# A change to a kernel

A Trainium2 kernel in Tile. Each change is traced through the code before it is run; then its result is given, and at the end why.

## The inputs

From the reference program:

~~~python
D_MODEL = 2048
BATCH = 1
SEQ = 256
DEPTH = 2
HEAD_DIM = 128
MIX_WIDTH = 2048
Q_BLOCK = 128
ROPE_THETA = 10000.0
EPS = 1e-6
MASKED = -1e30
FORCED = 1e9
NSA_HEADS = 8
NSA_KV_GROUPS = 2
NSA_CMP_LEN = 32
NSA_CMP_STRIDE = 16
NSA_CMP_HIDDEN = 256
NSA_SEL_LEN = 64
NSA_SEL_TOPN = 16
NSA_WINDOW = 512
DIFF_HEADS = 4
DIFF_QK_DIM = 64
DIFF_V_DIM = 128
DSA_HEADS = 12
DSA_KV_HEADS = 4
IDX_HEADS = 16
IDX_DIM = 64
DSA_TOPK_MAX = 256
MEM_HEADS = 4
MEM_LEN = 256
EVEN_SPLITS = (
    NSA_HEADS * HEAD_DIM,
    6 * NSA_KV_GROUPS * HEAD_DIM,
    NSA_HEADS * 3,
    NSA_HEADS * HEAD_DIM,
    DIFF_HEADS * 2 * DIFF_QK_DIM,
    DIFF_HEADS * 2 * DIFF_QK_DIM,
    DIFF_HEADS * DIFF_V_DIM,
    DIFF_HEADS * DIFF_V_DIM,
    MEM_HEADS * HEAD_DIM,
    MEM_HEADS * HEAD_DIM,
)
EVEN_IN = sum(EVEN_SPLITS)
ODD_IN = sum(ODD_SPLITS)
N_GROUPS = 4
GROUP_WIDTH = D_MODEL // N_GROUPS
HEAD_DIM_2 = 64
N_HEADS = GROUP_WIDTH // HEAD_DIM_2
RET_CHUNK = 128
HGRN_CHUNK = 32
def setup_inputs(seed=0):
    out = dict(first_inputs(seed))
    for name, value in second_inputs(seed + 1).items():
        if name != "x":
            out[name + "_2"] = value
    return out
def setup_inputs(seed=0):
    import zlib
    import numpy as np
    out = dict(_drawn_inputs(seed))
    spreads = {}
    factors = {'mem_norm_gain': 8.0,
     'mem_qk_gain': 6.76,
     'nsa_qk_gain': 4.892,
     'diff_qk_gain': 2.739,
     'diff_lambda': 3.585,
     'diff_subln_gain': 3.161,
     'dsa_qk_gain': 7.308,
     'mlstm_conv_b_2': 17.848,
     'mlstm_i_bias_2': 8.0,
     'rwkv_k_k_2': 64.0,
     'rwkv_ln_b_2': 13.369,
     'norm_post_mix_2': 2.727,
     'norm_post_ffn_2': 3.017,
     'hgrn_lb_logits_2': 4.503,
     'hgrn_norm_w_2': 4.988,
     'mlstm_norm_w_2': 7.411,
     'rwkv_w_up_2': 4.309,
     'rwkv_k_a_2': 4.41,
     'rwkv_ln_w_2': 5.288}
    for name, (base, spread) in spreads.items():
        noise = np.random.default_rng([zlib.crc32(name.encode()), seed]).standard_normal(out[name].shape)
        drawn = base * np.exp(spread * noise) if base else spread * noise
        out[name] = jnp.asarray(drawn.astype(out[name].dtype))
    for name, factor in factors.items():
        out[name] = (out[name] * factor).astype(out[name].dtype)
    return out
~~~

## The kernel

This version passes the check below. Parts that the changes do not touch are left out, as marked.

~~~python
import math
from contextlib import ExitStack, contextmanager
import numpy as np
import concourse.bacc as bacc
import concourse.bass as bass
import concourse.tile as tile
from concourse import bass_utils, mybir
FT = mybir.dt.float32
FR = mybir.dt.float32r
BF = mybir.dt.bfloat16
I32 = mybir.dt.int32
AF = mybir.ActivationFunctionType
OP = mybir.AluOpType
AX = mybir.AxisListType
PSUM = bass.MemoryType.PSUM
P = 128
T = 256
# ... lines 18 to 27 left out
class Slab:
    def __init__(self):
        self.parts, self.at, self.n = [], {}, 0
    def add(self, name, a):
        a = np.asarray(a)
        if a.shape[0] < P:
            a = np.concatenate([a, np.zeros((P - a.shape[0], a.shape[1]), a.dtype)], 0)
        self.at[name] = (self.n, a.shape[1])
        self.parts.append(a.astype(np.float32, copy=False))
        self.n += a.shape[1]
    def array(self):
        return np.ascontiguousarray(np.concatenate(self.parts, 1))
# ... lines 40 to 46 stand in the diff
    s.add("cos64", by_token(c))
    s.add("sin64", by_token(sn))
    for n, v in (("eps", EPS), ("one", 1.0), ("log1024", 10 * math.log(2.0))):
        s.add(n, np.full((P, 1), v))
    return s
def const1():
    s = Slab()
    i = np.arange(P)
    s.add("future", np.where(i[None, :] > i[:, None], BIG, 0.0))
    pos = np.arange(T)
    c, sn = rope_tables(pos, 64)
    s.add("cos128", by_token(c))
    s.add("sin128", by_token(sn))
    last = np.arange(15) * 16 + 31
    c, sn = rope_tables(last, 64)
    s.add("cosc", c)
    s.add("sinc", sn)
    seen = (last[None, :] <= pos[:, None]).astype(np.float32)
    s.add("cseen", by_token(seen))
    s.add("cbias", by_token(np.where(seen > 0, 0.0, BIG)))
    return s
def const2():
    s = Slab()
    i = np.arange(P)
    s.add("past", i[:, None] < i[None, :])
    s.add("now", i[:, None] <= i[None, :])
    s.add("later", np.where(i[:, None] > i[None, :], -BIG, 0.0))
    s.add("nstep", -((i[:, None] % 2 == 0) & (i[None, :] == i[:, None] + 1)).astype(np.float32))
    for h in (2, 4, 8, 16, 32, 64):
        b = np.repeat(np.arange(64 // h), h)
        s.add(f"low{h}", (i[:, None] // (2 * h) == b[None, :]) & (i[:, None] % (2 * h) >= h))
    for h in (1, 2, 4, 8, 16, 32, 64):
        s.add(f"same{h}", i[:, None] // h == i[None, :] // h)
    s.add("reset32", np.broadcast_to(np.arange(T) % 32 != 0, (P, T)))
    return s
def decay_table():
    lg = np.log1p(-np.exp2(-5.0 - np.arange(8, dtype=np.float32))).astype(np.float32)
# ... lines 84 to 106 stand in the diff
        self.nc.scalar.dma_start(tl, self.a[name])
        for k, (o, n) in slab.at.items():
            self.at[k] = tl[:, o : o + n]
    def scope(self, st, name, tags):
        self.lp, self.tags = st.enter_context(self.tc.tile_pool(name=name, bufs=1)), tags
    def c(self, name):
        return self.at[name]
    @contextmanager
    def using(self, **alias):
        old, self.alias = self.alias, {**self.alias, **alias}
        yield
# ... lines 118 to 120 left out
    def t(self, shape, tag, dt=FT):
        tag = self.alias.get(tag, tag)
        pool, n = (self.lp, self.tags[tag]) if tag in self.tags else (self.sp, SHARED[tag])
        return pool.tile(shape, dt, tag=tag, bufs=n, name=tag)
    def phase(self, **banks):
        self.banks, self.turn = banks, {k: 0 for k in banks}
    def bank(self, use="x"):
        use = self.alias.get(use, use)
        use = use if use in self.banks else "x"
        b = self.banks[use][self.turn[use] % len(self.banks[use])]
        self.turn[use] += 1
        return self.ps.tile([P, 512], FT, tag=f"b{b}", name=f"b{b}")
    def small(self, n, tag="small"):
        return self.t([P, 16], tag)[:, :n]
    def weights(self, src, j, n):
        nc = self.nc
        raw = self.t([P, 1024], "wraw")[:, : j * n].rearrange("p (j c) -> p j c", j=j)
        hi = self.t([P, 1024], "whi", FR)[:, : j * n].rearrange("p (j c) -> p j c", j=j)
        lo = self.t([P, 1024], "wlo", FR)[:, : j * n].rearrange("p (j c) -> p j c", j=j)
        nc.sync.dma_start(raw, src.rearrange("(j p) c -> p j c", p=P))
        nc.scalar.copy(hi, raw)
        nc.vector.tensor_sub(lo, raw, hi.bitcast(FT))
        return hi, lo
    def mm3(self, out, l, r, start, stop, **kw):
        for i, (x, y) in enumerate(((0, 0), (0, 1), (1, 0))):
            self.nc.tensor.matmul(out, l[x], r[y], start=start and i == 0, stop=stop and i == 2, **kw)
    def by_tokens(self, xg, w, c0, n):
        out = [self.bank("m") for _ in range(2)]
        j = min(16, 1 << int(math.log2(1024 // n)))
        for k in range(0, 16, j):
            wt = self.weights(w[k * P : (k + j) * P, c0 : c0 + n], j, n)
# ... lines 152 to 159 stand in the diff
        out = [self.bank("m").rearrange("p (a b) -> p a b", a=2)
               for _ in range((nb + 1) // 2)]
        j = 1024 // n
        for k in range(0, 16, j):
            wt = self.weights(w[k * P : (k + j) * P, c0 : c0 + n], j, n)
            for i in range(j):
# ... lines 166 to 172 stand in the diff
        out = self.bank("m")[:n, :T]
        wt = None
        j = 8
# ... lines 176 to 182 stand in the diff
        self.nc.scalar.copy(p, self.by_channels1(xg, w, c0, n))
        ps = self.bank()
        res = [ps[:, m * P : m * P + n] for m in range(2)]
        self.transposes(res, [p[:, m * P : m * P + P] for m in range(2)])
        return res
    def group_block(self, yg, w, k0, cb):
        ps = [self.bank("m") for _ in range(2)]
        for k in range(0, 4, 2):
            wt = self.weights(w[k0 + k * P : k0 + (k + 2) * P, cb * 512 : cb * 512 + 512], 2, 512)
# ... lines 192 to 206 left out
    def split(self, dst, src, scale=None):
        nc = self.nc
        hi, lo = dst
# ... lines 210 to 215 left out
    def transposes(self, out, srcs):
        for o, s in zip(out, srcs):
# ... lines 218 to 225 stand in the diff
                for i in range(2):
                    j = 2 * h + i
                    for m in range(2):
                        self.transposes([ps[:, i, m * P : m * P + P]], [X[g][:, m, j * P : j * P + P]])
# ... lines 230 to 237 stand in the diff
            for m in range(2):
                junk = self.t([P, 512], "tmp")
                self.nc.scalar.activation(junk, X[g][:, m], AF.Square, accum_out=ss[:, m, g : g + 1])
        return ss
    def rsqrt(self, out, v, tmp, by=None):
# ... lines 243 to 247 left out
        for _ in range(3):
# ... lines 249 to 253 left out
    def row_scale(self, ss):
        nc = self.nc
        st = self.t([P, 7, 2], "rows")
        nc.vector.tensor_reduce(st[:, 5], ss, AX.X, OP.add)
        nc.vector.tensor_scalar(st[:, 5], st[:, 5], 1.0 / D, EPS, OP.mult, OP.add)
        self.rsqrt(st[:, 0], st[:, 5], st[:, 6])
        nc.vector.tensor_scalar(st[:, 1], st[:, 0], -1.0, None, OP.mult)
        nc.vector.tensor_mul(st[:, 2], st[:, 0], st[:, 0])
        nc.vector.tensor_scalar(st[:, 3], st[:, 2], 1.0 / 128, None, OP.mult)
        nc.vector.tensor_scalar(st[:, 4], st[:, 2], 1.0 / 64, None, OP.mult)
        return {n: st[:, i] for i, n in enumerate(("r", "-r", "rr", "rr128", "rr64"))}
    def spread_rows(self, r):
        nc = self.nc
        ps = self.bank()
        for m in range(2):
            d = self.t([P, P], "diag")
            nc.vector.tensor_scalar(d, self.c("ident"), r[:, m : m + 1], None, OP.mult)
            nc.tensor.matmul(ps[:, m * P : m * P + P], self.c("ones"), d, start=True, stop=True)
        R = self.t([P, T], "R")
        nc.scalar.copy(R, ps[:, :T])
        return R
    def head_scale(self, src, nh, dh, rows=None, m=0, n=P, eps=EPS):
# ... lines 276 to 283 left out
    def gain_tables(self, tag, gain, cos, sin, dh, into=None):
        nc = self.nc
        n = cos.shape[1] // dh
        ab = self.t([P, 2, n, dh], tag) if into is None else into
        a, b = ab[:, 0], ab[:, 1]
        c3, s3 = (q.rearrange("p (m d) -> p m d", m=n) for q in (cos, sin))
        for m in range(n):
            nc.vector.tensor_mul(a[:, m], c3[:, m], gain)
            nc.vector.tensor_mul(
                b[:, m].rearrange("p (x y) -> p x y", x=2), s3[:, m].rearrange("p (x y) -> p x y", x=2),
                gain.rearrange("p (x y) -> p x y", x=2)[:, ::-1])
        return a, b
    def rope(self, dst, src, ct, st, nh, dh):
        nc = self.nc
        n = src.shape[0]
        tmp = self.t([P, 512], "tmp")[:n, : nh * dh]
# ... lines 300 to 310 left out
        ps = self.bank()[:, : n * nk]
# ... lines 312 to 329 left out
        ps = self.bank()[:, : n * nk].rearrange("p (h k t) -> p h k t", h=n, k=k)
# ... lines 331 to 340 left out
    def y_turn(self, yg, m, y, scale=None):
        ps = self.bank().rearrange("p (a b) -> p a b", a=4)
        for j in range(4):
            self.transposes([ps[:, j]], [y[:, j * P : j * P + P]])
        if scale is None or scale.shape[1] == 1:
            self.split([q[:, :, m * P : m * P + P] for q in yg], ps, scale)
        else:
            for j in range(4):
                self.split([q[:, j, m * P : m * P + P] for q in yg], ps[:, j], scale[:, j : j + 1])
    def reci(self, src, n, by=None):
        nc = self.nc
        o = self.small(n)
        nc.vector.reciprocal(o, src)
        if by is not None:
# ... lines 355 to 376 stand in the diff
                nc.vector.tensor_mul(k.rearrange("p (h d) -> p h d", h=4), ps[m].rearrange("p (h d) -> p h d", h=4),
                                     f.unsqueeze(2).to_broadcast([P, 4, 128]))
# ... lines 379 to 381 left out
            ps = self.by_tokens(mg, w, 512, 512)
            for m in range(2):
                nc.scalar.activation(v[:, m], ps[m], AF.Identity, scale=rows["r"][:, m : m + 1])
            res.append((kT, v))
        return res
    def gate_rows(self, xg, w, c0, rows):
        ps = self.by_tokens(xg, w, c0, 512)
# ... lines 389 to 392 left out
    def mem_in(self, l, xg, w, cq, cz, rows):
# ... lines 394 to 396 left out
        ps = self.by_tokens(xg, w, cq, 512)
        qT, fs = self.t([P, 4, T], "g4"), []
# ... lines 399 to 406 left out
    def mem_attention(self, proj, kv, yg):
        nc = self.nc
        qT, fs, sz = proj
# ... lines 410 to 427 left out
    def q_roped(self, ps, nh, dh, tabs, rows, m, qT):
        f = self.head_scale(ps, nh, dh, rows, m)
        q = self.t([P, 512], "tok")[:, : nh * dh]
        self.rope(q, ps, tabs[0][:, m], tabs[1][:, m], nh, dh)
        self.block_turn(qT, q, m)
        return f
    def block_turn(self, dst, src, m):
# ... lines 435 to 437 left out
        self.nc.scalar.copy(dst[:, :, m * P : m * P + P], b)
    def k_roped(self, ps, nh, dh, tabs, rows, m, kT):
# ... lines 440 to 442 left out
        kn = self.t([P, 512], "tok")[:, :n]
        nc.vector.tensor_mul(kn.rearrange("p (h d) -> p h d", h=nh), ps.rearrange("p (h d) -> p h d", h=nh),
                             f.unsqueeze(2).to_broadcast([P, nh, dh]))
# ... lines 446 to 455 stand in the diff
        for h in range(2):
            for g in range(2):
                nc.vector.tensor_add(blk[:, h * 16 : h * 16 + 16, g], tv[:, :, g, h : h + 15],
# ... lines 459 to 472 stand in the diff
        nc.vector.tensor_copy(hT[:, :, :30], b[:, :64].rearrange("p (a b) -> p a b", a=2)[:, :, :30])
        w2 = self.t([P, 2, P], "w2")
# ... lines 475 to 480 left out
        return o[:15, :256]
    def layer0(self, X, kv):
# ... lines 483 to 504 stand in the diff
                                 f.unsqueeze(2).to_broadcast([15, 2, 128]))
# ... lines 506 to 522 stand in the diff
                kt = self.t([P, 2, 2, 256], "g4")
                k, v = kt[:, 0], kt[:, 1]
                for m in range(2):
                    self.k_roped(ps[m][:, :256], 2, 128, tk[b], rows, m, k)
                    nc.scalar.activation(v[:, m], ps[m][:, 256:], AF.Identity, scale=rows["r"][:, m : m + 1])
                kT.append(k)
                vs.append(v)
# ... lines 530 to 538 left out
        wo = self.a["w_out"][0]
        yga = [self.pair("yt") for _ in range(2)]
        for gi in range(2):
# ... lines 542 to 553 left out
        for i, yg in enumerate((ygd, ygm)):
# ... lines 555 to 562 left out
        ps = self.bank()[:, :64].rearrange("p (h c) -> p h c", h=4)
# ... lines 564 to 603 left out
    def diff_in(self, xg, w, rows, tq, tk):
        nc = self.nc
        ps = self.by_tokens(xg, w, 3608, 512)
        qT = self.t([P, 4, T], "g4")
        fs = [self.q_roped(ps[m], 8, 64, tq, rows, m, qT) for m in range(2)]
        ps = self.by_tokens(xg, w, 4120, 512)
# ... lines 610 to 612 left out
        ps = self.by_tokens(xg, w, 4632, 512)
# ... lines 614 to 617 left out
    def diff(self, proj, yg):
        nc = self.nc
        qT, fs, kT, v, sz = proj
        lv = self.c("lam").rearrange("p (a b d) -> p a b d", a=2, b=2)
        pr = self.t([P, 2, 64], "lam")
# ... lines 623 to 632 left out
        for m in range(2):
# ... lines 634 to 656 left out
            for h in range(4):
                c = slice(h * P, h * P + P)
                nc.vector.scalar_tensor_tensor(y[:, c], o[:, c], f[:, h : h + 1], sz[m][:, c], OP.mult, OP.mult)
            self.y_turn(yg, m, y, g)
# ... lines 661 to 667 stand in the diff
        tab = self.t([P, 2, 2, 2, P], "g4")
        tk = self.gain_tables("", self.c("dsaq1"), self.c("cos128"), self.c("sin128"), 128, into=tab[:, 0])
        half = lambda n, m: self.c(n)[:, m * 64 : m * 64 + 64]
        with self.on_the_way():
            ps = self.turned_back(xg, w, 3584, 80)
            kiT = self.t([P, 1, T], "vc")
            ws = []
            for m in range(2):
                wi = self.small(16, "wi")
                nc.vector.tensor_scalar(wi, ps[m][:, 64:80], rows["rr"][:, m : m + 1], 1.0 / 32, OP.mult, OP.mult)
                ws.append(wi)
# ... lines 679 to 703 left out
        yg = []
        wo = self.a["w_out"][1]
        for c in range(3):
            with self.on_the_way():
                ps = self.by_tokens(xg, w, 512 * c, 512)
                qT = self.t([P, 4, T], "g4")
                fs = [self.q_roped(ps[m], 4, 128, tq, rows, m, qT) for m in range(2)]
# ... lines 711 to 742 left out
    def pick(self, m, qi, kiT, wi):
# ... lines 744 to 746 left out
        acc = self.t([P, T], "k1")[:, :nk]
        for h0 in range(0, 16, 2 * step):
            for par in range(2):
# ... lines 750 to 757 left out
                for i in range(step):
# ... lines 759 to 762 left out
                    else:
                        nc.vector.scalar_tensor_tensor(acc, s, wi[:, h : h + 1], acc, OP.mult, OP.add)
        last = acc[:, m * P : m * P + P]
        nc.vector.tensor_add(last, last, self.c("future"))
        for _ in range(8):
            mx = self.small(8)
            nc.vector.max(mx, acc)
            nc.vector.match_replace(acc, mx, acc, -3e38)
        nb = self.t([P, T], "pick", BF)[:, :nk]
        nc.vector.tensor_scalar(nb, acc, -2e38, BIG, OP.is_gt, OP.mult)
        last = nb[:, m * P : m * P + P]
        nc.vector.tensor_add(last, last, self.c("future"))
# ... lines 775 to 781 stand in the diff
        for b in range(0, n, 2):
            ps = self.bank().rearrange("p (a t) -> p a t", a=2)
            for i in range(min(2, n - b)):
                self.nc.tensor.matmul(ps[:, i], self.c("pair"), src[:, b + i], start=True, stop=True)
            res.append(ps)
        return res
    def by_tokens1(self, xg, w, c0, n):
        out = self.bank("m")[:, : 2 * n].rearrange("p (m c) -> p m c", m=2)
        j = min(16, 1 << int(math.log2(1024 // n)))
        for k in range(0, 16, j):
            wt = self.weights(w[k * P : (k + j) * P, c0 : c0 + n], j, n)
# ... lines 793 to 799 stand in the diff
    def scaled_rows(self, ps, rows, func):
        v = self.t([P, 2, T], "g2")
# ... lines 802 to 804 left out
    def turned_rows(self, dst, y):
# ... lines 806 to 809 left out
        dst(b)
    def retention(self, hf, xg, w, rows, tabs, yg):
# ... lines 812 to 822 left out
        qT, kT = qk
# ... lines 824 to 839 left out
        of = o.rearrange("p m c -> p (m c)")
# ... lines 841 to 852 left out
    def hgrn(self, l, hf, xg, w, yg):
# ... lines 854 to 860 left out
        if l:
            for i in range(2):
                kt = 2 * hf + i
                up = lb[:, 4 + kt : 5 + kt]
                nc.vector.tensor_scalar(k[:, i], k[:, i], up, 0.125, OP.mult, OP.mult)
                nc.vector.tensor_scalar(lf[:, i], lf[:, i], up, lb[:, kt : kt + 1], OP.mult, OP.add)
        else:
            nc.vector.tensor_scalar(k, k, 0.125, None, OP.mult)
        nc.vector.tensor_scalar(lf, lf, 2.0 ** -60, None, OP.max)
        q = g2()
# ... lines 871 to 877 stand in the diff
        cum = {}
        for n in (32, 128):
            cm = g2()
            for b in range(2):
                if n == 32:
                    nc.vector.tensor_tensor_scan(cm[:, b], self.c("reset32"), lf[:, b], 0.0, OP.mult, OP.add)
                else:
                    for m in range(2):
                        t = slice(m * P, m * P + P)
# ... lines 887 to 892 left out
        nc.tensor.matmul(o.rearrange("p a t -> p (a t)"), self.c("ident"), dg.rearrange("p a t -> p (a t)"),
                         start=True, stop=False, skip_group_check=True)
        for h in (128, 64, 32, 16, 8, 4, 2, 1):
# ... lines 896 to 915 left out
            vc = self.t([P, 384], "a3")[:, :T]
# ... lines 917 to 938 left out
        for i in range(2):
            kt = 2 * hf + i
            nc.vector.scalar_tensor_tensor(rs[:, i], o[:, i], self.c(f"hgrnw{l}")[:, kt : kt + 1], rs[:, i],
                                           OP.mult, OP.mult)
        nc.vector.tensor_mul(rs, rs, sg)
        self.split([y[:, 2 * hf : 2 * hf + 2] for y in yg], rs)
# ... lines 945 to 951 stand in the diff
                             start=True, stop=True)
        G = [self.t([P, 512], "g2")[:8] for _ in range(2)]
        ai, F, x, M = (G[i // 2][:, i % 2 * T : i % 2 * T + T] for i in range(4))
        nc.vector.tensor_scalar(x, gt[:, T : 2 * T], self.c(f"fb{l}")[:8], None, OP.add)
        nc.scalar.activation(M, x, AF.Abs)
        nc.scalar.activation(M, M, AF.Exp, scale=-1.0)
        nc.scalar.activation(M, M, AF.Ln, bias=self.c("one")[:8])
        nc.vector.scalar_tensor_tensor(x, x, 0.0, M, OP.min, OP.subtract)
        for m in range(2):
            t = slice(m * P, m * P + P)
# ... lines 962 to 973 left out
        at = self.t([P, 2, 2, 8], "gate")
        nc.vector.tensor_copy(at, b)
        return MX, at
    def mlstm(self, l, hf, xg, w, rows, gates, yg):
        nc = self.nc
        MX, at = gates
# ... lines 980 to 994 left out
        qT, kT = qk
# ... lines 996 to 999 left out
        for h in range(4):
# ... lines 1001 to 1004 left out
            for c0 in (0, T):
                nc.tensor.matmul(pd[:, c0 : c0 + P], self.identb, self.laterb, start=c0 == 0, stop=False,
                                 skip_group_check=True)
# ... lines 1008 to 1032 left out
        def out(b):
            for i in range(2):
                kt = 2 * hf + i
                self.split([q[:, kt] for q in yg], b[:, i], self.c(f"mlw{l}")[:, kt : kt + 1])
        self.turned_rows(out, y)
    def shifted(self, ps, dst, mu, one_mu):
        nc = self.nc
        p = self.rows_out(ps)
        for i in range(2):
# ... lines 1042 to 1048 stand in the diff
        wup, gup, vdown = lora[:, :512], lora[:, 512:1024], lora[:, 1024:].rearrange("p (b c) -> p b c", b=4)
        mu = self.c(f"mu{l}")
        nmu = self.t([P, 18], "nmu")
# ... lines 1052 to 1054 left out
        col = lambda n, i: self.c(n + str(l))[:, i : i + 1]
        r2 = lambda: self.t([P, 2, T], "r2")
        shifted = lambda c0, n, dst: self.shifted(self.by_channels(xg, w, 6160 + c0 * P, 256)[0], dst,
# ... lines 1058 to 1067 left out
        else:
# ... lines 1069 to 1071 left out
            for kt in range(4):
                nc.tensor.matmul(ps, vdown[:, kt], v[kt // 2][:, kt % 2], start=kt == 0, stop=kt == 3)
            vd = self.t([P, T], "r1")[:32]
            nc.scalar.copy(vd, ps)
            for b in range(2):
                ps = self.bank().rearrange("p (a t) -> p a t", a=2)
                sv, df = r2(), r2()
                for i in range(2):
                    kt = 2 * b + i
                    nc.tensor.matmul(ps[:, i], vup[:, kt * P : kt * P + P], vd, start=True, stop=True)
                    nc.scalar.activation(sv[:, i], ps[:, i], AF.Sigmoid, bias=col("v0", kt))
# ... lines 1083 to 1088 stand in the diff
                k, r, sg, a, g, kk, t1, bv = (r2() for _ in range(8))
            else:
                k, r, sg, a, g, kk, t1, bv = (x[:, i].rearrange("p (a t) -> p a t", a=2)
# ... lines 1092 to 1094 left out
            for dst, q, n in ((sg, slice(0, 64), "w0"), (a, slice(64, 128), "a0")):
                ps = self.bank().rearrange("p (a t) -> p a t", a=2)
                for i in range(2):
                    kt = 2 * hf + i
                    nc.tensor.matmul(ps[:, i], wup[q, kt * P : kt * P + P], lw[q, 0], start=True, stop=True)
                for i in range(2):
                    kt = 2 * hf + i
                    nc.scalar.activation(dst[:, i], ps[:, i], AF.Sigmoid, bias=col(n, kt))
            ps = self.bank().rearrange("p (a t) -> p a t", a=2)
            for i in range(2):
                kt = 2 * hf + i
# ... lines 1106 to 1108 left out
    def rwkv_half(self, l, hf, r, k, v, sg, a, g, kk, t1, bv, nka, yg):
# ... lines 1110 to 1112 left out
        col = lambda n, i: self.c(n + str(l))[:, 2 * hf + i : 2 * hf + i + 1]
# ... lines 1114 to 1160 left out
        for m in range(2):
# ... lines 1162 to 1178 left out
            nc.vector.tensor_add(it, it, self.c("ident").unsqueeze(1).to_broadcast([P, 4, P]))
# ... lines 1180 to 1198 left out
            for par in range(2):
                ps = self.bank()[:, :P].rearrange("p (i c) -> p i c", i=2)
                for i in range(2):
                    h = 2 * par + i
                    _, _, q, c = heads[h]
# ... lines 1204 to 1213 left out
            for par in range(2):
                ps = self.bank()[:, :P].rearrange("p (i c) -> p i c", i=2)
                for i in range(2):
                    h = 2 * par + i
                    _, _, q, c = heads[h]
# ... lines 1219 to 1223 left out
            if m == 0:
                ps = self.bank()[:, :P].rearrange("p (i c) -> p i c", i=2)
                for h in range(4):
                    _, i, q, c = heads[h]
# ... lines 1228 to 1233 left out
            mean, var, f, tmp = (self.small(4) for _ in range(4))
# ... lines 1235 to 1253 left out
    def last_group(self, yg, w, k0, acc, gain):
        nc = self.nc
        ss = self.t([P, 2, 4], "ss")
        for cb in range(4):
            ps = self.group_block(yg, w, k0, cb)
            pg = self.t([P, 512], "y")
            nc.sync.dma_start(pg, gain[cb * 512 : cb * 512 + 512].partition_broadcast(P))
            for m in range(2):
                x = acc[cb][m]
                nc.vector.tensor_add(x, ps[m], x)
                junk = self.t([P, 512], "tmp")
                nc.scalar.activation(junk, x, AF.Square, accum_out=ss[:, m, cb : cb + 1])
# ... lines 1266 to 1295 stand in the diff
        for hf in range(2):
            self.hgrn(l, hf, xg, w, ys[1])
        for hf in range(2):
            self.retention(hf, xg, w, rows, tabs, ys[0])
# ... lines 1300 to 1321 stand in the diff
            ps = self.by_tokens(xg, wg, g * 512, 512)
            s = [self.t([P, 512], "g2") for _ in range(2)]
            for m in range(2):
                nc.scalar.activation(s[m], ps[m], AF.Silu, scale=rows["r"][:, m : m + 1])
            ps = self.by_tokens(xg, wu, g * 512, 512)
            for m in range(2):
                nc.vector.scalar_tensor_tensor(s[m], ps[m], rows["r"][:, m : m + 1], s[m], OP.mult, OP.mult)
            if last is not None:
                self.out_group(last, wd, (g - 1) * 512, acc, g == 1)
            last = self.pair("yt")
# ... lines 1332 to 1353 stand in the diff
    s.add("subln", cols(a["diff_subln_gain"][0]))
    return s
def param2(a):
# ... lines 1357 to 1363 stand in the diff
            s.add(n + str(l), cols(f(k, l)))
        s.add(f"convw{l}", f("mlstm_conv_w", l).reshape(4, 8, P).transpose(2, 1, 0).reshape(P, 32))
        s.add(f"ib{l}", f("mlstm_i_bias", l)[:, None])
        s.add(f"fb{l}", f("mlstm_f_bias", l)[:, None])
    s.add("v01", cols(f("rwkv_v0", 0)))
    return s
def lora_arrays(a):
    res = []
    for l in range(2):
        f = lambda n: np.asarray(a[n + "_2"])
        wa = np.concatenate([f("rwkv_w_up")[l], f("rwkv_a_up")[l]], 0)
        vd = f("rwkv_v_down")[0].reshape(4, P, 32).transpose(1, 0, 2).reshape(P, P)
        res.append(np.concatenate([wa, f("rwkv_g_up")[l], vd], 1))
    return np.ascontiguousarray(np.stack(res))
def block1(e):
# ... lines 1379 to 1390 stand in the diff
        e.layer1(X, e.x_pairs(X, e.c("gain1")), kv[1])
    return X
def block2(e, X):
    nc = e.nc
    with ExitStack() as st:
        e.scope(st, "second", SECOND)
        e.load_slab(e.lp, "consts2", const2())
        e.load_slab(e.lp, "params2", e.params[1])
        e.identb = e.lp.tile([P, P], BF, name="identb2")
        nc.vector.tensor_copy(e.identb, e.c("ident"))
        e.laterb = e.lp.tile([P, P], BF, name="laterb")
        nc.vector.tensor_copy(e.laterb, e.c("later"))
        lb = e.lp.tile([P, 12], FT, name="lb")
# ... lines 1404 to 1410 left out
        nc.vector.tensor_mul(lb[:, :4], lb[:, :4], mx)
        nc.vector.tensor_mul(lb[:, 4:8], lb[:, 4:8], mx)
# ... lines 1413 to 1435 stand in the diff
        for g in range(4):
            for m in range(2):
                nc.sync.dma_start(out[m * P : m * P + P, g * 512 : g * 512 + 512], X[g][:, m])
    res = bass_utils.run_bass_kernel_spmd(
        nc, [{f"in_{k}_dram": np.ascontiguousarray(v) for k, v in arrays.items()}], core_ids=[0])
    return res.results[0]["out_0_dram"].reshape(1, T, D)
~~~

## The check

Each version is built for the chip and then run in the instruction-level simulator with its race detector on. The run must end, and the outputs must be finite and agree with the reference within bounds. A version can fail by a data race, a semaphore race, a deadlock, NaN or inf, wrong values, a read of memory that it has not written, or a refusal by the build. The simulator fills memory that was never written with NaN and refuses most reads of bytes that still belong to an earlier tile. Tile gives a tile its slot at its first write; tiles of one tag take their slots in the order in which the code first writes them, while other ready work may be reordered; a deadlock over slots is found when the kernel is built.

## Change 1, to the kernel above

~~~diff
--- before.py
+++ after.py
@@ -40,7 +40,6 @@
 def const0():
     s = Slab()
     i = np.arange(P)
-    s.add("ident", np.eye(P))
     s.add("ones", np.ones((P, P)))
     s.add("pair", i[:, None] // 64 == i[None, :] // 64)
     c, sn = rope_tables(np.arange(T), 32)
@@ -84,23 +83,32 @@
     rel = np.arange(T)[None, :] - np.arange(P)[:, None]
     d = np.exp(lg[:, None, None] * np.maximum(rel, 0).astype(np.float32)[None]) * (rel >= 0)
     return np.ascontiguousarray(d.transpose(1, 0, 2).astype(np.float32).reshape(P, -1))
-SHARED = dict(X=4, xt=8, yt=4, wraw=3, whi=3, wlo=3, rows=3, ss=2, R=1, diag=1, tmp=2, etmp=1, tok=2, y=2, small=16, esmall=12, col=4)
+SHARED = dict(X=4, xt=8, yt=4, wraw=3, whi=3, wlo=3, rows=3, ss=2, R=1, diag=1, tmp=2, etmp=1, tok=2, y=2, small=14, esmall=12, col=2)
 FIRST = dict(g4=10, soft=3, softT=3, mk=2, mv=2, tq=1, k1=3, vc=1, w2=1, grow=1, kcT=1, hT=1, sc=2, gate=2, wi=2,
              pick=2, lam=1, lamv=1)
 SECOND = dict(r2=16, g2=12, r1=4, a3=2, vf=2, mx=1, lora=1, nmu=1, mid=4, st=1, rtab=2, gate=3, den=2)
 BANKS1 = dict(m=(0, 1, 2, 3), e=(4,), x=(5, 6), o=(7,))
 BANKS_MIX = dict(m=(0, 1, 2), r=(3, 4), x=(5, 6), o=(7,))
 BANKS_FFN = dict(m=(0, 1, 2, 3, 4, 5), x=(6, 7))
+class Later:
+    def __init__(self, make):
+        self.make, self.made = make, {}
+    def __getitem__(self, i):
+        if i not in self.made:
+            self.made[i] = self.make(i)
+        return self.made[i]
 def halves(X):
-    return [[x[:, m] for m in range(2)] for x in X]
+    return [[X[g][:, m] for m in range(2)] for g in range(4)]
 class Emitter:
-    def __init__(self, tc, st, a):
+    def __init__(self, tc, st, a, gains):
         self.tc, self.nc, self.a = tc, tc.nc, a
         self.sp = st.enter_context(tc.tile_pool(name="sp", bufs=1))
         self.ps = st.enter_context(tc.tile_pool(name="ps", bufs=1, space=PSUM))
         self.alias, self.banks = {}, {}
         self.dp = st.enter_context(tc.tile_pool(name="dp", bufs=2, space=bass.MemoryType.DRAM))
         self.at, self.tags = {}, {}
+        self.side = iter(())
+        self.load_slab(self.sp, "gains", gains)
         self.load_slab(self.sp, "consts0", const0())
     def load_slab(self, pool, name, slab):
         tl = pool.tile([P, slab.n], FT, name=name)
@@ -152,8 +160,9 @@
             for i in range(j):
                 kt = k + i
                 for m in range(2):
-                    x = [q[:, kt % 4, m * P : m * P + P] for q in xg[kt // 4]]
+                    x = self.x_part(xg, kt, slice(m * P, m * P + P))
                     self.mm3(out[m][:, :n], x, [q[:, i] for q in wt], kt == 0, kt == 15)
+            next(self.side, None)
         return [o[:, :n] for o in out]
     def by_channels(self, xg, w, c0, n):
         nb = n // P
@@ -166,7 +175,7 @@
                 kt = k + i
                 for b in range(nb):
                     self.mm3(out[b // 2][:, b % 2], [q[:, i, b * P : b * P + P] for q in wt],
-                             [q[:, kt % 4] for q in xg[kt // 4]],
+                             self.x_part(xg, kt),
                              kt == 0 and b % 2 == 0, kt == 15, skip_group_check=True)
         return out
     def by_channels1(self, xg, w, c0, n):
@@ -176,7 +185,7 @@
         for kt in range(16):
             if kt % j == 0:
                 wt = self.weights(w[kt * P : (kt + j) * P, c0 : c0 + n], j, n)
-            self.mm3(out, [q[:, kt % j] for q in wt], [q[:, kt % 4] for q in xg[kt // 4]], kt == 0, kt == 15)
+            self.mm3(out, [q[:, kt % j] for q in wt], self.x_part(xg, kt), kt == 0, kt == 15)
         return out
     def turned_back(self, xg, w, c0, n):
         p = self.t([P, 512], "tok")[:n, :T]
@@ -218,8 +227,7 @@
             n = s.shape[0]
             self.nc.tensor.transpose(o, s, self.c("ident")[:n, :n])
     def x_pairs(self, X, gain, tag="xt"):
-        res = []
-        for g in range(4):
+        def make(g):
             pr = self.pair(tag)
             for h in range(2):
                 ps = self.bank("m").rearrange("p (a b) -> p a b", a=2)
@@ -230,8 +238,16 @@
                 for i in range(2):
                     kt = 4 * g + 2 * h + i
                     self.split([q[:, 2 * h + i] for q in pr], ps[:, i], gain[:, kt : kt + 1])
-            res.append(pr)
-        return res
+            return pr
+        return Later(make)
+    def x_part(self, xg, kt, rows=slice(None)):
+        g = kt // 4
+        if isinstance(xg, Later) and kt % 4 == 0:
+            xg[g], xg[min(g + 1, 3)]
+        return [q[:, kt % 4, rows] for q in xg[g]]
+    def row_scale_of(self, X):
+        rows = Later(lambda i: self.row_scale(self.squares(X)))
+        return Later(lambda n: rows[0][n])
     def squares(self, X, tag="ss"):
         ss = self.t([P, 2, 4], tag)
         for g in range(4):
@@ -355,22 +371,28 @@
             nc.vector.tensor_mul(o, o, by)
         return o
     def load_rows(self, src, tag):
-        res = []
-        for g in range(4):
+        def make(g):
             x = self.t([P, 2, 512], tag)
             self.nc.sync.dma_start(x, src[:, g * 512 : g * 512 + 512].rearrange("(m p) c -> p m c", p=P))
-            res.append(x)
-        return res
+            return x
+        return Later(make)
     def mem_keys(self):
         nc = self.nc
         M = self.load_rows(self.a["mem"], "g4")
         mg = self.x_pairs(M, self.c("gainm"), "g4")
-        rows = self.row_scale(self.squares(M))
+        rows = self.row_scale_of(M)
         res = []
         for l in range(2):
             w = self.a["mem_w_kv"][l]
             kT, v = self.t([P, 4, T], "mk"), self.t([P, 2, 512], "mv")
             ps = self.by_tokens(mg, w, 0, 512)
+            if l == 0:
+                self.load_slab(self.lp, "consts1", const1())
+                self.load_slab(self.lp, "params1", self.params[0])
+                self.identb = self.lp.tile([P, P], BF, name="identb")
+                nc.vector.tensor_copy(self.identb, self.c("ident"))
+                self.futureb = self.lp.tile([P, P], BF, name="futureb")
+                nc.vector.tensor_copy(self.futureb, self.c("future"))
             for m in range(2):
                 f = self.head_scale(ps[m], 4, 128, rows, m)
                 k = self.t([P, 512], "tok")
@@ -446,10 +468,10 @@
         k = self.t([P, 512], "tok")[:, :n]
         self.rope(k, kn, tabs[0][:, m], tabs[1][:, m], nh, dh)
         self.block_turn(kT, k, m)
-    def compress(self, ps, R, j):
+    def blocks(self, ps, j):
         nc = self.nc
         tT = self.t([P, 512], "tmp").rearrange("p (g t) -> p g t", g=2)
-        nc.vector.tensor_mul(tT, ps, R.unsqueeze(1).to_broadcast([P, 2, T]))
+        nc.vector.tensor_mul(tT, ps, self.R[0].unsqueeze(1).to_broadcast([P, 2, T]))
         blk = self.t([P, 1024], "g4")[:, :960].rearrange("p (l g c) -> p l g c", l=32, g=2)
         pe = self.c(f"cpos{j}")
         tv = tT.rearrange("p g (c l) -> p l g c", l=16)
@@ -459,14 +481,20 @@
                                      pe[:, h * 16 : h * 16 + 16].unsqueeze(2).to_broadcast([P, 16, 15]))
         bp = [self.t([P, 1024], "g4", FR)[:, :960].rearrange("p (l c) -> p l c", l=32) for _ in range(2)]
         self.split(bp, blk.rearrange("p l g c -> p l (g c)"))
-        hp = self.bank("m")
-        w1 = self.a["nsa_cmp_w1"][0, j]
-        for k in range(0, 32, 4):
-            wt = self.weights(w1[k * P : k * P + 512], 4, 256)
-            for i in range(4):
-                self.mm3(hp[:30, :256], [q[:, k + i] for q in bp], [q[:, i] for q in wt], k + i == 0, k + i == 31)
+        return bp
+    def hidden(self, bps, hp):
+        for j, bp in enumerate(bps):
+            w1 = self.a["nsa_cmp_w1"][0, j]
+            for k in range(0, 32, 4):
+                wt = self.weights(w1[k * P : k * P + 512], 4, 256)
+                for i in range(4):
+                    self.mm3(hp[:30, j], [q[:, k + i] for q in bp], [q[:, i] for q in wt], k + i == 0, k + i == 31,
+                             skip_group_check=True)
+                yield
+    def compressed(self, hp, j):
+        nc = self.nc
         hid = self.t([P, 512], "tok")[:30, :256]
-        nc.scalar.activation(hid, hp[:30, :256], AF.Silu)
+        nc.scalar.activation(hid, hp[:30, j], AF.Silu)
         b = self.bank()
         self.transposes([b[:, i * 32 : i * 32 + 30] for i in range(2)], [hid[:, i * P : i * P + P] for i in range(2)])
         hT = self.t([P, 2, 32], "hT")
@@ -483,22 +511,32 @@
         nc = self.nc
         w = self.a["even_w_in"][0]
         xg = self.x_pairs(X, self.c("gain0"))
-        rows = self.row_scale(self.squares(X))
-        R = self.spread_rows(rows["r"])
-        gq = self.t([P, P], "grow")
-        nc.vector.tensor_scalar(gq, self.c("nsaq0"), 128 ** -0.5, None, OP.mult)
-        tq = self.gain_tables("tq", gq, self.c("cos128"), self.c("sin128"), 128)
-        tab = self.t([P, 2, 2, 2, P], "g4")
-        tk = [self.gain_tables("", self.c(f"nsaq{2 + b}"), self.c("cos128"), self.c("sin128"), 128, into=tab[:, b])
-              for b in range(2)]
-        tc = self.gain_tables("k1", self.c("nsaq1"), self.c("cosc"), self.c("sinc"), 128)
-        gd = self.t([P, P], "grow")[:, :64]
-        nc.vector.tensor_scalar(gd, self.c("diffq0"), 64 ** -0.5, None, OP.mult)
-        tdq = self.gain_tables("k1", gd, self.c("cos64"), self.c("sin64"), 64)
-        tdk = self.gain_tables("k1", self.c("diffq1"), self.c("cos64"), self.c("sin64"), 64)
+        rows = self.row_scale_of(X)
+        self.R = Later(lambda i: self.spread_rows(rows["r"]))
         with self.on_the_way():
             ps = self.by_channels(xg, w, 1024, 512)
-            kc = self.compress(ps[0], R, 0)
+            gq = self.t([P, P], "grow")
+            nc.vector.tensor_scalar(gq, self.c("nsaq0"), 128 ** -0.5, None, OP.mult)
+            tq = self.gain_tables("tq", gq, self.c("cos128"), self.c("sin128"), 128)
+            tab = self.t([P, 2, 2, 2, P], "g4")
+            tk = [self.gain_tables("", self.c(f"nsaq{2 + b}"), self.c("cos128"), self.c("sin128"), 128, into=tab[:, b])
+                  for b in range(2)]
+            tc = self.gain_tables("k1", self.c("nsaq1"), self.c("cosc"), self.c("sinc"), 128)
+            gd = self.t([P, P], "grow")[:, :64]
+            nc.vector.tensor_scalar(gd, self.c("diffq0"), 64 ** -0.5, None, OP.mult)
+            tdq = self.gain_tables("k1", gd, self.c("cos64"), self.c("sin64"), 64)
+            tdk = self.gain_tables("k1", self.c("diffq1"), self.c("cos64"), self.c("sin64"), 64)
+            hp = self.bank("o").rearrange("p (j c) -> p j c", j=2)
+            self.side = self.hidden([self.blocks(ps[j], j) for j in range(2)], hp)
+            qT, fs = [], []
+            for gi in range(2):
+                ps = self.by_tokens(xg, w, gi * 512, 512)
+                q = self.t([P, 4, T], "g4")
+                fs.append([self.q_roped(ps[m], 4, 128, tq, rows, m, q) for m in range(2)])
+                qT.append(q)
+            for _ in self.side:
+                pass
+            kc = self.compressed(hp, 0)
             f = self.head_scale(kc, 2, 128, n=15)
             kn = self.t([P, 512], "tok")[:15, :256]
             nc.vector.tensor_mul(kn.rearrange("p (h d) -> p h d", h=2), kc.rearrange("p (h d) -> p h d", h=2),
@@ -506,17 +544,12 @@
             kr = self.t([P, 512], "tok")[:15, :256]
             self.rope(kr, kn, tc[0][:15, 0], tc[1][:15, 0], 2, 128)
             b = self.bank()
-            self.transposes([b[:, g * 16 : g * 16 + 15] for g in range(2)], [kr[:, g * P : g * P + P] for g in range(2)])
+            self.transposes([b[:, g * 16 : g * 16 + 15] for g in range(2)],
+                            [kr[:, g * P : g * P + P] for g in range(2)])
             kcT = self.t([P, 2, 16], "kcT")
             nc.vector.tensor_copy(kcT[:, :, :15], b[:, :32].rearrange("p (g c) -> p g c", g=2)[:, :, :15])
             vc = self.t([P, T], "vc")[:15]
-            nc.vector.tensor_copy(vc, self.compress(ps[1], R, 1))
-            qT, fs = [], []
-            for gi in range(2):
-                ps = self.by_tokens(xg, w, gi * 512, 512)
-                q = self.t([P, 4, T], "g4")
-                fs.append([self.q_roped(ps[m], 4, 128, tq, rows, m, q) for m in range(2)])
-                qT.append(q)
+            nc.vector.tensor_copy(vc, self.compressed(hp, 1))
             kT, vs = [], []
             for b in range(2):
                 ps = self.by_tokens(xg, w, 1536 + 512 * b, 512)
@@ -661,7 +694,7 @@
     def layer1(self, X, xg, kv):
         nc = self.nc
         w = self.a["odd_w_in"][0]
-        rows = self.row_scale(self.squares(X))
+        rows = self.row_scale_of(X)
         gq = self.t([P, P], "grow")
         nc.vector.tensor_scalar(gq, self.c("dsaq0"), 128 ** -0.5, None, OP.mult)
         tq = self.gain_tables("tq", gq, self.c("cos128"), self.c("sin128"), 128)
@@ -775,7 +808,7 @@
         return nb
     def rows_out(self, ps):
         p = self.t([P, 2, T], "tok")
-        self.nc.vector.tensor_mul(p, ps, self.R.unsqueeze(1).to_broadcast([P, 2, T]))
+        self.nc.vector.tensor_mul(p, ps, self.R[0].unsqueeze(1).to_broadcast([P, 2, T]))
         return p
     def pair_sums(self, src, n):
         res = []
@@ -793,7 +826,7 @@
             for i in range(j):
                 kt = k + i
                 for m in range(2):
-                    x = [q[:, kt % 4, m * P : m * P + P] for q in xg[kt // 4]]
+                    x = self.x_part(xg, kt, slice(m * P, m * P + P))
                     self.mm3(out[:, m], x, [q[:, i] for q in wt], kt == 0 and m == 0, kt == 15,
                              skip_group_check=True)
         return out
@@ -871,7 +904,7 @@
         nc.scalar.activation(q, proj(2048), AF.Silu)
         v = g2()
         nc.vector.tensor_mul(v, self.by_channels(xg, w, 3072 + 256 * hf, 256)[0],
-                             self.R.unsqueeze(1).to_broadcast([P, 2, T]))
+                             self.R[0].unsqueeze(1).to_broadcast([P, 2, T]))
         sg = g2()
         nc.scalar.activation(sg, proj(3584), AF.Sigmoid)
         nc.scalar.activation(lf, lf, AF.Ln)
@@ -945,7 +978,7 @@
     def mlstm_gates(self, l, xg, w, rows):
         nc = self.nc
         g = self.t([P, T], "y")[:16]
-        nc.vector.tensor_mul(g, self.by_channels1(xg, w, 6144, 16), self.R[:16])
+        nc.vector.tensor_mul(g, self.by_channels1(xg, w, 6144, 16), self.R[0][:16])
         gt = self.bank()[:8]
         for i in range(2):
             nc.tensor.matmul(gt[:, i * T : i * T + T], self.c("ident")[:16, 8 * i : 8 * i + 8], g,
@@ -1042,7 +1075,7 @@
             m, n = mu[:, i : i + 1], one_mu[:, i : i + 1]
             nc.vector.tensor_scalar(dst[:, i], p[:, i], n, None, OP.mult)
             nc.vector.scalar_tensor_tensor(dst[:, i, 1:], p[:, i, : T - 1], m, dst[:, i, 1:], OP.mult, OP.add)
-    def rwkv(self, l, xg, w, yg):
+    def rwkv(self, l, X, keep, xg, w, yg):
         nc = self.nc
         lora = self.t([P, 1152], "lora")
         nc.scalar.dma_start(lora, self.a["lora"][l])
@@ -1083,6 +1116,8 @@
                 nc.vector.tensor_sub(df, self.vf[b], v[b])
                 nc.vector.tensor_mul(df, df, sv)
                 nc.vector.tensor_add(v[b], v[b], df)
+        for g in range(4):
+            nc.scalar.dma_start(keep[g], X[g])
         xs = [self.t([P, 2, 512], "X") for _ in range(4)]
         for hf in range(2):
             if hf == 0:
@@ -1266,30 +1301,30 @@
                 nc.vector.tensor_mul(x, x, pg)
         return self.row_scale(ss)["r"]
     def add_scaled(self, dst, acc, r, old):
-        for g in range(4):
-            for m in range(2):
-                self.nc.vector.scalar_tensor_tensor(dst[g][m], acc[g][m], r[:, m : m + 1], old[g][m],
+        def make(g):
+            for m in range(2):
+                self.nc.vector.scalar_tensor_tensor(dst[g][:, m], acc[g][m], r[:, m : m + 1], old[g][m],
                                                     OP.mult, OP.add)
+            return dst[g]
+        return Later(make)
     def mixing(self, l, X):
         nc = self.nc
         w = self.a["w_in_2"][l]
         self.phase(**BANKS_MIX)
         keep = self.dp.tile([4, P, 2, 512], FT, name="keep")
-        for g in range(4):
-            nc.sync.dma_start(keep[g], X[g])
         xg = self.x_pairs(X, self.c(f"premix{l}"))
-        rows = self.row_scale(self.squares(X))
-        self.R = self.spread_rows(rows["r"])
-        tabs = []
-        for m in range(2):
+        rows = self.row_scale_of(X)
+        self.R = Later(lambda i: self.spread_rows(rows["r"]))
+        def table(m):
             tb = self.t([P, 4, 64], "rtab")
             for i, (n, f) in enumerate((("cos64", 1.0), ("sin64", 1.0), ("cos64", 0.125), ("sin64", 0.125))):
                 nc.vector.tensor_scalar(tb[:, i], self.c(n)[:, m * 64 : m * 64 + 64], rows["r"][:, m : m + 1], f,
                                         OP.mult, OP.mult)
-            tabs.append(tb)
+            return tb
+        tabs = Later(table)
         ys = [self.pair("yt") for _ in range(4)]
         with self.using(x="r", small="esmall"):
-            self.rwkv(l, xg, w, ys[3])
+            self.rwkv(l, X, keep, xg, w, ys[3])
         gates = self.mlstm_gates(l, xg, w, rows)
         for hf in range(2):
             self.mlstm(l, hf, xg, w, rows, gates, ys[2])
@@ -1300,22 +1335,22 @@
         new = [self.t([P, 2, 512], "X") for _ in range(4)]
         acc = halves(new)
         wo = self.a["w_out_2"][l]
-        for i, g in enumerate((2, 1, 0)):
+        for i, g in enumerate((3, 2, 1)):
             self.out_group(ys[g], wo, g * 512, acc, i == 0)
-        r = self.last_group(ys[3], wo, 3 * 512, acc, self.a["norm_post_mix_2"][l])
         def old(g, m):
             x = self.t([P, 512], "g2")
             nc.vector.tensor_copy(x[:, :1], acc[3][1][:, :1])
             nc.sync.dma_start(x, keep[g, :, m])
             return x
-        self.add_scaled(acc, acc, r, [[old(g, m) for m in range(2)] for g in range(4)])
-        return new
+        olds = [[old(g, m) for m in range(2)] for g in range(4)]
+        r = self.last_group(ys[0], wo, 0, acc, self.a["norm_post_mix_2"][l])
+        return self.add_scaled(new, acc, r, olds)
     def ffn(self, l, X):
         nc = self.nc
         self.phase(**BANKS_FFN)
         wg, wu, wd = (self.a[f"w_ffn_{n}_2"][l] for n in ("gate", "up", "down"))
         xg = self.x_pairs(X, self.c(f"preffn{l}"))
-        rows = self.row_scale(self.squares(X))
+        rows = self.row_scale_of(X)
         acc = [[self.t([P, 512], "r2") for _ in range(2)] for _ in range(4)]
         last = None
         for g in range(11):
@@ -1332,22 +1367,28 @@
             for m in range(2):
                 self.y_turn(last, m, s[m])
         r = self.last_group(last, wd, 10 * 512, acc, self.a["norm_post_ffn_2"][l])
-        X = halves(X)
-        self.add_scaled(X, acc, r, X)
+        return self.add_scaled(X, acc, r, halves(X))
 def cols(v):
     return np.ascontiguousarray(np.asarray(v).reshape(-1, P).T)
 def rep(v):
     return np.broadcast_to(np.asarray(v).reshape(1, -1), (P, np.asarray(v).size))
+def gain_slab(a):
+    s = Slab()
+    s.add("ident", np.eye(P))
+    s.add("gainm", cols(a["mem_norm_gain"]))
+    for l in range(2):
+        s.add(f"gain{l}", cols(a["norm_gain"][l]))
+        s.add(f"premix{l}", cols(a["norm_pre_mix_2"][l]))
+        s.add(f"preffn{l}", cols(a["norm_pre_ffn_2"][l]))
+    return s
 def param_slab(a):
     s = Slab()
     for l in range(2):
-        s.add(f"gain{l}", cols(a["norm_gain"][l]))
         s.add(f"memq{l}", cols(a["mem_qk_gain"][l, 0]))
         s.add(f"memk{l}", cols(a["mem_qk_gain"][l, 1]))
         s.add(f"dsaq{l}", rep(a["dsa_qk_gain"][0, l]))
         s.add(f"diffq{l}", rep(a["diff_qk_gain"][0, l]))
         s.add(f"cpos{l}", np.asarray(a["nsa_cmp_pos"])[0, l].T)
-    s.add("gainm", cols(a["mem_norm_gain"]))
     for l in range(4):
         s.add(f"nsaq{l}", rep(a["nsa_qk_gain"][0, l]))
     s.add("lam", rep(a["diff_lambda"][0]))
@@ -1357,7 +1398,7 @@
     s = Slab()
     f = lambda n, l: np.asarray(a[n + "_2"])[l]
     for l in range(2):
-        for n, k in (("premix", "norm_pre_mix"), ("preffn", "norm_pre_ffn"), ("hgrnw", "hgrn_norm_w"),
+        for n, k in (("hgrnw", "hgrn_norm_w"),
                      ("mlw", "mlstm_norm_w"), ("mu", "rwkv_mu"), ("w0", "rwkv_w0"), ("a0", "rwkv_a0"),
                      ("kk", "rwkv_k_k"), ("ka", "rwkv_k_a"), ("rk", "rwkv_r_k"), ("lnw", "rwkv_ln_w"),
                      ("lnb", "rwkv_ln_b"), ("convb", "mlstm_conv_b"), ("hlog", "hgrn_lb_logits")):
@@ -1379,12 +1420,6 @@
     with ExitStack() as st:
         e.phase(**BANKS1)
         e.scope(st, "first", FIRST)
-        e.load_slab(e.lp, "consts1", const1())
-        e.load_slab(e.lp, "params1", e.params[0])
-        e.identb = e.lp.tile([P, P], BF, name="identb")
-        e.nc.vector.tensor_copy(e.identb, e.c("ident"))
-        e.futureb = e.lp.tile([P, P], BF, name="futureb")
-        e.nc.vector.tensor_copy(e.futureb, e.c("future"))
         kv = e.mem_keys()
         X = e.load_rows(e.a["x"], "X")
         e.layer0(X, kv[0])
@@ -1413,23 +1448,23 @@
         e.at["lb"] = lb
         for l in range(2):
             X = e.mixing(l, X)
-            e.ffn(l, X)
+            X = e.ffn(l, X)
     return X
 WEIGHTS = ("mem_w_kv", "w_out", "even_w_in", "nsa_cmp_w1", "nsa_cmp_w2", "odd_w_in", "w_in_2", "w_out_2",
            "w_ffn_gate_2", "w_ffn_up_2", "w_ffn_down_2", "norm_post_mix_2", "norm_post_ffn_2")
 def kernel(**inputs):
     a = {k: np.asarray(v) for k, v in inputs.items()}
-    params = [param_slab(a), param2(a)]
+    params, gains = [param_slab(a), param2(a)], gain_slab(a)
     arrays = {k: a[k] for k in WEIGHTS}
     arrays.update(x=a["x"][0], mem=a["mem"][0], lora=lora_arrays(a), v_up=a["rwkv_v_up_2"][0], decay=decay_table(),
-                  consts0=const0().array(), consts1=const1().array(), consts2=const2().array(),
+                  gains=gains.array(), consts0=const0().array(), consts1=const1().array(), consts2=const2().array(),
                   params1=params[0].array(), params2=params[1].array())
     nc = bacc.Bacc("TRN2", target_bir_lowering=False, num_devices=1)
     aps = {k: nc.dram_tensor(f"in_{k}_dram", v.shape, mybir.dt.from_np(v.dtype), kind="ExternalInput").ap()
            for k, v in arrays.items()}
     out = nc.dram_tensor("out_0_dram", (T, D), FT, kind="ExternalOutput").ap()
     with tile.TileContext(nc) as tc, ExitStack() as st:
-        e = Emitter(tc, st, aps)
+        e = Emitter(tc, st, aps, gains)
         e.params = params
         X = block1(e)
         X = block2(e, X)
~~~

### Trace

1. Hunks in diff order.
- `const0`: `ident` moves to a new slab. Tags: `small` 16 to 14, `col` 4 to 2. New class `Later`, `halves` by index, `gains` slab loaded in `sp`, `self.side`.
- `by_tokens`, `by_channels`, `by_channels1`, `by_tokens1`: operand comes from `x_part`; `by_tokens` also calls `next(self.side, None)`.
- `x_pairs`: the body becomes `make(g)`, run on demand. It uses `bank("m")` and tag `xt` or `g4`. `x_part`, `row_scale_of` are new.
- `load_rows`: lazy. `mem_keys`: lazy rows; `consts1`, `params1`, `identb`, `futureb` loaded after the first `by_tokens`.
- `compress` split into `blocks`, `hidden`, `compressed`; `hp` on bank use `o`.
- `layer0`: tables and q projections reordered. `layer1`, `rows_out`, `hgrn`, `mlstm_gates`: lazy rows and `self.R[0]`.
- `rwkv`: writes `keep` on the scalar queue. `add_scaled`, `mixing`, `ffn`: lazy results, output groups in order 3, 2, 1, 0.
- Slabs: gains moved out of params; `block1`, `block2` and `kernel` follow.

2. Names. `gain_slab` adds `ident`, `gainm`, `gain{l}`, `premix{l}`, `preffn{l}`. The constructor sets `self.at, self.tags = {}, {}` before `self.load_slab(self.sp, "gains", gains)`, and `arrays` gets `gains=gains.array()`. `e.params = params` stands before `block1(e)`, so `self.params[0]` in `mem_keys` exists. The first readers of `future` and `memk` come after the load in code order. Names close.

3. Is the `g4` count of `mem_keys` safe? `FIRST` gives 10. If `pair` (left out) takes two tiles, as its hi/lo users show, the first writes run M0, p0, p0', M1, p1, p1', M2, p2, p2', M3: ten tiles. p3 and p3' then need M0 and M1 back. Those are last read by `squares(M)`, emitted later, whose `AF.Square` reads only M and writes `tmp` and `ss`. It can run early as ready work, unless a `tmp` tile first written ahead of it waits for `ps`. On that condition no cycle comes from `g4`.

4. PSUM banks in that same call. `e.phase(**BANKS1)` sets `m=(0, 1, 2, 3)` and every turn to 0. `bank` counts `self.turn[use] += 1` at each call and returns a tile of tag `b{b}`; the pool is `bufs=1`, so each bank has one slot. Are the banks of the lazy transposes free when they are made inside an open projection?

The first caller is `self.by_tokens(mg, w, 0, 512)`. `mg` is now a `Later`; nothing was made before. By hand:
- `out = [self.bank("m") for _ in range(2)]`: turns 0, 1, tiles on b0, b1, unwritten yet.
- kt=0, m=0: `xg[g], xg[min(g + 1, 3)]` makes g=0 and g=1. Each `make` calls `bank("m")` once for each `h`. g=0: turns 2, 3, b2, b3. g=1: turns 4, 5, b0, b1. These are written and emptied by `split` before any matmul into `out` is emitted. Slots go at first write, so g=1's tiles hold b0, b1 first and free them; `out[0]` and `out[1]` take them next. Fine so far.
- kt=4: g=1 is cached, g=2 is made: turns 6, 7, b2, b3. Free after g=0's splits. Fine.
- kt=8: g=3 is made: turns 8, 9, and 8 % 4 = 0, 9 % 4 = 1: b0, b1.

5. Who holds b0, b1 at kt=8? `out[0]` and `out[1]`, first written at kt=0 with `start`. Their matmuls run to `kt == 15`, and `ps[m]` is read after that by `head_scale` and the key multiply. So their release needs the matmuls of kt=12 to 15. Those read `xg[3]`, whose parts are produced by `self.split(... ps[:, i] ...)` from the transposes into g=3's new tiles on b0 and b1. g=3's first write waits for `out` to release b0; `out` waits for g=3's pair. That is a closed cycle.

6. Could reordering break it? g=3's tile might take b0 before `out` does, but tiles of one tag are first written in code order, and `out[0]`'s write at kt=0 precedes g=3's transposes at kt=8. Could the alias alter `m`? `mem_keys` is called straight from `block1`, outside any `using`, and `use if use in self.banks` keeps `m`. Could the turn be offset? `phase` is called just before; only `load_slab` and pool setup lie between, and the printed `load_slab` lines show a DMA only. Before the change, `x_pairs` finished all 8 bank turns ahead of `by_tokens`, so the cycle is new.

7. The same shape elsewhere, briefly. `layer0`: `by_channels` of 512 takes two `m` banks, then pairs take 2, 2, 2, 2; the fourth again lands on `out`'s two of four. `BANKS_FFN` with six banks: out 2, g0 2, g1 2, then g2 at kt=4 wraps onto `out`'s banks. So the fault is repeated.

8. `hidden`: `hp[:30, 0]` and `hp[:30, 1]` share bank 7. The PSUM page of the Trainium skill says a `first_mm` matmul clears the written bits of the whole bank in its quadrants, not the data. `for j` is outer, so j=0 is complete after k=28 before j=1 starts; nothing accumulates afterwards into j=0. Two `by_tokens` calls of 8 trips each advance 16 yields, and `for _ in self.side` drains the remainder. That closes on the loop nest.

9. `keep`: now written in `rwkv` before `xs` takes the `X` slots, and read by `old` much later with the DRAM tile as its dependency. The new `X` tiles wait for release, which includes the DMA's reads. No race visible in the printed lines.

10. Weighing. The bank cycle of steps 4 to 6 is met in the first projection and holds on every schedule, because slot order within one tag is fixed. No earlier wrong name or illegal operand appeared. The left-out `pair` and `head_scale` do not bear on banks b0 and b1. The forecast is a deadlock over PSUM slots found while the kernel is being built.

Verdict before the run: it deadlocks (chance of passing: 4 in 100).

### Result

The version deadlocked.

~~~text
DeadlockException: Deadlock detected!
Tile col_8168 (needed by I-8169, InstTensorScalarPtr from kernel.py::418) is waiting for a slot of tag 'col' (without tag= or offset=, a tile's tag is its name) of pool 'sp' (bufs=2); all of that tag's slots are held by col_4503, col_4723.
Tile tq_5521 (needed by I-5522, InstTensorTensor from kernel.py::307) is waiting for a slot of tag 'tq' (without tag= or offset=, a tile's tag is its name) of pool 'first' (bufs=1); all of that tag's slots are held by tq_1238.
Tile w2_2094 (needed by I-2095, InstDMACopy from kernel.py::503) is waiting for a slot of tag 'w2' (without tag= or offset=, a tile's tag is its name) of pool 'first' (bufs=1); all of that tag's slots are held by w2_2048.
Tile b0_220 (needed by I-223, InstMatmult from kernel.py::228) is waiting for a slot of tag 'b0' (without tag= or offset=, a tile's tag is its name) of pool 'ps' (bufs=1); all of that tag's slots are held by b0_72.
Tile b1_231 (needed by I-232, InstMatmult from kernel.py::228) is waiting for a slot of tag 'b1' (without tag= or offset=, a tile's tag is its name) of pool 'ps' (bufs=1); all of that tag's slots are held by b1_73.
Tile whi_535 (needed by I-538, InstTensorCopy from kernel.py::149) is waiting for a slot of tag 'whi' (without tag= or offset=, a tile's tag is its name) of pool 'sp' (bufs=3); all of that tag's slots are held by whi_271, whi_289, whi_517.
Tile wraw_594 (needed by I-597, InstDMACopy from kernel.py::148) is waiting for a slot of tag 'wraw' (without tag= or offset=, a tile's tag is its name) of pool 'sp' (bufs=3); all of that tag's slots are held by wraw_534, wraw_558, wraw_576.
If the tiles on a line above must be live at the same time, raise bufs= for their tag or give some of them another tag.
  line 1466, in kernel: with tile.TileContext(nc) as tc, ExitStack() as st:
~~~

## Trying a fix

Steps 4 to 6 found this fault: `b0_72` and `b1_73` are the open `out` tiles of the first `by_tokens`, and `b0_220` and `b1_231` are group 3's transposes made inside it. Lazy transposes need banks outside `m`, in every phase. The `col`, `tq`, `w2`, `whi` and `wraw` waits are likely downstream.

~~~diff
--- before.py
+++ after.py
@@ -231,5 +231,5 @@
             pr = self.pair(tag)
             for h in range(2):
-                ps = self.bank("m").rearrange("p (a b) -> p a b", a=2)
+                ps = self.bank().rearrange("p (a b) -> p a b", a=2)
                 for i in range(2):
                     j = 2 * h + i
@@ -394,4 +394,5 @@
                 self.futureb = self.lp.tile([P, P], BF, name="futureb")
                 nc.vector.tensor_copy(self.futureb, self.c("future"))
+                rows["r"]
             for m in range(2):
                 f = self.head_scale(ps[m], 4, 128, rows, m)
@@ -1450,4 +1451,5 @@
             X = e.mixing(l, X)
             X = e.ffn(l, X)
+        X = [X[g] for g in range(4)]
     return X
 WEIGHTS = ("mem_w_kv", "w_out", "even_w_in", "nsa_cmp_w1", "nsa_cmp_w2", "odd_w_in", "w_in_2", "w_out_2",
~~~

Transposes on `x`, or its alias, leave the open `m` banks alone in all three phases. Forcing `rows` before `head_scale` keeps the `tmp` tiles of `squares` ahead of any that it likely takes, so `M` can free `g4`. The last lazy sum is now emitted before pool `second` closes. What remains is `col=2`, `small=14`, and left-out aliases or helpers that could hide another slot cycle. A pass is more likely than not. Chance of passing: 72 in 100.

The patched version passed the check.

The run shows that the three hunks together cure the deadlock for the check. Moving the `x_pairs` transposes off `m` is the one that removes the waits on `b0` and `b1` in the message. The patched version was not run on a chip. Laziness stays, but the transposes now share banks with other `x` work. `rows["r"]` guesses at the left-out `head_scale`, and the alias at `on_the_way`. Neither that hunk, which fixes when the squares of `M` are emitted, nor the sum forced in `block2` was tested alone.

## Why change 1 failed

Each bank tag has one slot (`bufs=1`), taken in code order of first writes, so a producer made lazily inside an open accumulation must not need a slot that the accumulator holds until the producer is done. The rule comes from the code and the message. The old loop made all four groups before `out` was written, so their banks were free again by then.

On a chip. The build stops while the instructions are being ordered, so no program exists and nothing reaches a chip.

The trace in hindsight. Steps 4 and 5 decided it; their turns, banks and kt=8 hold.

One step is false on the printed lines. Step 6: "only `load_slab` and pool setup lie between". After the change only `e.scope` lies between `phase` and `mem_keys`; the `consts1` and `params1` loads moved inside, after the first `by_tokens`. The conclusion about turns stands.

The bank waits in the message are those of the first projection alone, so no run shows step 7's other sites failing. Its FFN count is right; its `layer0` case sits under `on_the_way`, whose body is left out. The one changed `bank` call in `x_pairs` covers both.

Step 3 rests on the left-out `pair` and, because `rows` is lazy, on the left-out `head_scale`: if that first wrote a `tmp` tile from `ps`, the squares' `tmp` tiles would wait behind it. The patched version passed with `M` still on `g4` and the count at 10, but with `rows` forced ahead of `head_scale`; no run shows whether the unforced order would pass too. No step tested `col` cut from 4 to 2, which the patched version keeps.

To carry over. When a producer is made lazy and so runs inside its consumer's open accumulation, replay the bank counter over the whole loop and check that no producer tile lands on a bank the accumulator must hold until that producer finishes.
